# A change to a kernel

A Trainium2 kernel in Tile. Each change is traced through the code before it is run; then its result is given, and at the end why.

## The inputs

From the reference program:

~~~python
D_MODEL = 1024
BATCH = 1
SEQ = 256
DEPTH = 1
DEC_BATCH = 1
DEC_SEQ = 1024
PAST_LEN = 128
RET_HEADS = 4
RET_DK = 256
RET_DV = 256
RET_QK_W = RET_HEADS * RET_DK
RET_V_W = RET_HEADS * RET_DV
RET_CHUNK = 128
ROPE_BASE = 10000.0
POOL_WINDOWS = (2, 4, 8, 16)
POOL_GROUPS = 4
POOL_GW = 256
POOL_W = POOL_GROUPS * POOL_GW
MEM_TOKENS = 256
MEM_HEADS = 4
MEM_HD = 256
MEM_W = MEM_HEADS * MEM_HD
N_BRANCH = 3
D_FF = 2816
CONV_W = 3
EPS = 1e-6
IN_SPLITS = (RET_QK_W, 2 * RET_QK_W, 2 * RET_QK_W + RET_V_W, 2 * RET_QK_W + 2 * RET_V_W,
             2 * RET_QK_W + 2 * RET_V_W + POOL_W, 2 * RET_QK_W + 2 * RET_V_W + POOL_W + MEM_W)
IN_COLS = 2 * RET_QK_W + 2 * RET_V_W + POOL_W + MEM_W + N_BRANCH * D_MODEL
kernel_name = "hybrid_retention_pool_memory_encoder"
_drawn_inputs = setup_inputs
def setup_inputs(seed: int = 0) -> dict:
    key = jax.random.key(seed)
    ks = jax.random.split(key, 26)
    f32 = jnp.float32
    def nrm(k, shape, scale):
        return jax.random.normal(k, shape, f32) * scale
    def gain(k, shape):
        return 1.0 + 0.05 * jax.random.normal(k, shape, f32)
    decay_base = jnp.log(2.0 ** (5.0 + jnp.arange(RET_HEADS, dtype=f32)) - 1.0)
    L = DEPTH
    return {
        "x_prompt": nrm(ks[0], (BATCH, SEQ, D_MODEL), 1.0),
        "x_sample": nrm(ks[1], (DEC_BATCH, DEC_SEQ, D_MODEL), 1.0),
        "mem_prompt": nrm(ks[2], (BATCH, MEM_TOKENS, D_MODEL), 1.0),
        "mem_sample": nrm(ks[3], (DEC_BATCH, MEM_TOKENS, D_MODEL), 1.0),
        "g_mix_pre": gain(ks[4], (L, D_MODEL)),
        "g_mix_post": gain(ks[5], (L, D_MODEL)),
        "g_mem": gain(ks[6], (L, D_MODEL)),
        "w_in": nrm(ks[7], (L, D_MODEL, IN_COLS), D_MODEL ** -0.5),
        "decay_fwd": decay_base[None, :] + 0.1 * jax.random.normal(ks[8], (L, RET_HEADS), f32),
        "decay_bwd": decay_base[None, :] + 0.1 * jax.random.normal(ks[9], (L, RET_HEADS), f32),
        "ret_gn": gain(ks[10], (L, RET_V_W)),
        "w_ret_out": nrm(ks[11], (L, RET_V_W, D_MODEL), RET_V_W ** -0.5),
        "pool_w": nrm(ks[12], (L, POOL_GROUPS, POOL_GW, POOL_GW), POOL_GW ** -0.5),
        "pool_scale": gain(ks[13], (L, POOL_W)),
        "w_pool_out": nrm(ks[14], (L, POOL_W, D_MODEL), POOL_W ** -0.5),
        "w_mem_kv": nrm(ks[15], (L, D_MODEL, 2 * MEM_W), D_MODEL ** -0.5),
        "w_mem_out": nrm(ks[16], (L, MEM_W, D_MODEL), MEM_W ** -0.5),
        "w_o": nrm(ks[17], (L, D_MODEL, D_MODEL), D_MODEL ** -0.5),
        "g_ffn_pre": gain(ks[18], (L, D_MODEL)),
        "g_ffn_post": gain(ks[19], (L, D_MODEL)),
        "w_up": nrm(ks[20], (L, D_MODEL, 2 * D_FF), D_MODEL ** -0.5),
        "conv_w": nrm(ks[21], (L, CONV_W, 2 * D_FF), CONV_W ** -0.5),
        "conv_b": nrm(ks[22], (L, 2 * D_FF), 0.02),
        "w_down": nrm(ks[23], (L, D_FF, D_MODEL), D_FF ** -0.5),
    }
def setup_inputs(seed=0):
    import zlib
    import numpy as np
    out = dict(_drawn_inputs(seed))
    spreads = {}
    factors = {'g_mem': 8.0, 'conv_b': 3.553, 'ret_gn': 8.0, 'pool_scale': 8.0}
    for name, (base, spread) in spreads.items():
        noise = np.random.default_rng([zlib.crc32(name.encode()), seed]).standard_normal(out[name].shape)
        drawn = base * np.exp(spread * noise) if base else spread * noise
        out[name] = __import__('jax').numpy.asarray(drawn.astype(out[name].dtype))
    for name, factor in factors.items():
        out[name] = (out[name] * factor).astype(out[name].dtype)
    return out
~~~

## The kernel

This version passes the check below. Parts that the changes do not touch are left out, as marked.

~~~python
from contextlib import ExitStack
import concourse.bass as bass
import concourse.tile as tile
from concourse import mybir
from concourse._compat import with_exitstack
from concourse.masks import make_identity
F32 = mybir.dt.float32
F32R = mybir.dt.float32r
I32 = mybir.dt.int32
AF = mybir.ActivationFunctionType
ALU = mybir.AluOpType
AX = mybir.AxisListType
PSUM = bass.MemoryType.PSUM
DRAM = bass.MemoryType.DRAM
P = 128
D = 1024
TP = 256
TS = 1024
T = TP + TS
KC = D // P
NT = T // P
H = 4
HD = 256
MEM = 256
TM = 2 * MEM
C = 256
NCH = T // C
DFF = 2816
NF = DFF // P
# ... lines 30 to 32 left out
PAD = 16
PW = PAD + TP + PAD + TS + PAD
PCOLS = PW - 2 * PAD
SLOT = 2 * 2 * 642
PK = {}
_o = 0
for _n, _w in (("g_mix_pre", KC), ("g_mem", KC), ("g_ffn_pre", KC), ("ret_gn", KC), ("pool_scale", KC),
               ("conv_w", 2 * NF * 3), ("conv_b", 2 * NF), ("decay_fwd", H), ("decay_bwd", H)):
# ... lines 41 to 45 left out
for _n, _w in ([("ip1", 2), ("cm1j", 2), ("cmi", 2), ("j", 2)]
               + [(f"s{w}", w // 2) for w in WINDOWS] + [(f"e{w}", w // 2 - 1) for w in WINDOWS]):
    KCN[_n] = (_o, _w)
    _o += _w
KC_W = _o
class Weights:
    RAW, RING = 2, 4
    def __init__(self, nc, pool, srcs):
        self.nc, self.pool, self.srcs = nc, pool, srcs
# ... lines 55 to 60 stand in the diff
            self.nc.sync.dma_start(out=t, in_=self.srcs[self.n_load])
            self.raw[self.n_load] = t
            self.n_load += 1
    def split(self):
        if not self.can_split():
            return
        if self.n_split >= self.n_load:
            self.load()
        h = self.pool.tile([P, 1024], F32R, tag="wh", name="wh", bufs=self.RING)
        l = self.pool.tile([P, 1024], F32R, tag="wl", name="wl", bufs=self.RING)
        self.split_to(h[:], l[:])
        self.hl[self.n_split - 1] = (h, l)
# ... lines 73 to 79 stand in the diff
        self.load()
        self.split()
    def take(self, n=1):
        self.n_done = self.n_taken
        while self.n_split < self.n_taken + n:
            self.split()
        out = [self.hl.pop(self.n_taken + i) for i in range(n)]
        self.n_taken += n
        while self.n_split < self.n_taken + 2 and self.can_split():
            self.split()
        return out
    def can_split(self):
        return self.n_split < min(self.limit, self.load_limit, self.n_done + self.RING)
@with_exitstack
def encoder(ctx: ExitStack, tc: tile.TileContext, a: dict):
# ... lines 95 to 101 stand in the diff
    def slot(shape, dt=F32R):
        n = slots["n"]
        slots["n"] += 1
        pool, tag, bufs = (big, "b", 8) if n % 10 < 8 else (slots["bx"], "bx", 2)
        t = pool.tile([P, SLOT], dt, tag=tag, name=tag, bufs=bufs)
        size = 1
        for s in shape:
            size *= s
        v = t[:, 0:size]
        names = "abcd"[:len(shape)]
        if len(shape) > 1:
            v = v.rearrange(f"p ({' '.join(names)}) -> p {' '.join(names)}",
                            **{k: s for k, s in zip(names[1:], shape[1:])})
        return v
    def hilo(src, hi, lo, scale=None):
        if scale is None:
            nc.scalar.activation(hi, src, AF.Copy)
            nc.vector.tensor_tensor(out=lo, in0=src, in1=hi.bitcast(F32), op=ALU.subtract)
        else:
            nc.scalar.activation(hi, src, AF.Copy, scale=scale)
            nc.vector.scalar_tensor_tensor(out=lo, in0=src, scalar=scale, in1=hi.bitcast(F32),
                                           op0=ALU.mult, op1=ALU.subtract)
    def mm3(out, ah, al, bh, bl, first, last):
        nc.tensor.matmul(out, ah, bh, start=first, stop=False)
        nc.tensor.matmul(out, ah, bl, start=False, stop=False)
        nc.tensor.matmul(out, al, bh, start=False, stop=last)
    def rsqrt(pool, v, n, mul):
# ... lines 129 to 131 left out
        nc.vector.tensor_scalar(out=x, in0=v, scalar1=mul, scalar2=EPS, op0=ALU.mult, op1=ALU.add)
        nc.vector.tensor_scalar(out=y[:].bitcast(I32), in0=x[:].bitcast(I32), scalar1=1, scalar2=None,
                                op0=ALU.logical_shift_right)
        nc.vector.tensor_scalar(out=y[:].bitcast(I32), in0=y[:].bitcast(I32), scalar1=-1.0,
                                scalar2=float(0x5F3759DF), op0=ALU.mult, op1=ALU.add)
        for _ in range(3):
            nc.vector.tensor_tensor(out=t, in0=y[:], in1=y[:], op=ALU.mult)
            nc.vector.scalar_tensor_tensor(out=t, in0=t[:], scalar=-0.5, in1=x[:], op0=ALU.mult, op1=ALU.mult)
            nc.vector.scalar_tensor_tensor(out=y, in0=t[:], scalar=1.5, in1=y[:], op0=ALU.add, op1=ALU.mult)
        return y
    def rsqrt_act(pool, v, between=None):
# ... lines 143 to 151 left out
        nc.vector.scalar_tensor_tensor(out=y, in0=t[:], scalar=1.5, in1=y[:], op0=ALU.add, op1=ALU.mult)
        return y
    w_in = a["w_in"]
    srcs = [a["w_kv"][i] for i in range(16)]
    srcs += [w_in[40 + i] for i in range(8)]
    srcs += [w_in[16 + i] for i in range(8)]
    for h in range(H):
        srcs += [w_in[32 + 2 * h], w_in[33 + 2 * h], w_in[2 * h], w_in[2 * h + 1]]
    srcs += [w_in[8 + i] for i in range(8)]
    srcs += [w_in[24 + i] for i in range(8)]
    srcs += [w_in[48 + i] for i in range(24)]
    srcs += [a["w_mem_out"][i] for i in range(8)]
# ... lines 164 to 175 stand in the diff
    warm = const.tile([P, 1], F32, name="warm")
    nc.scalar.activation(warm, ident[:, 0:1], AF.Exp)
    pk = const.tile([P, PK_W], F32, name="pk")
    kc = const.tile([P, KC_W], F32, name="kc")
    def col(name, i=0, n=1):
        o, _ = PK[name]
        return pk[:, o + i:o + i + n]
    def kcol(name):
        o, w = KCN[name]
        return kc[:, o:o + w]
    km_d = [dram.tile([P, 2, TM], F32, name=f"km{h}") for h in range(H)]
    vm_d = [dram.tile([P, 4, HD], F32, name=f"vm{h}") for h in range(H)]
    q_d = [dram.tile([P, NCH, 2, C], F32, name=f"qd{h}") for h in range(H)]
    k_d = [dram.tile([P, NCH, 2, C], F32, name=f"kd{h}") for h in range(H)]
    v_d = [dram.tile([P, NCH, 2, HD], F32, name=f"vd{h}") for h in range(H)]
    g_d = [dram.tile([P, 2, T], F32, name=f"gd{h}") for h in range(H)]
    st_d = [dram.tile([P, 6, 2, HD], F32, name=f"std{h}") for h in range(H)]
    om_d = [dram.tile([P, 2, T], F32, name=f"omd{h}") for h in range(H)]
    yp_d = [dram.tile([P, 2, T], F32, name=f"ypd{h}") for h in range(H)]
    yr_d = [dram.tile([P, 2, T], F32, name=f"yrd{h}") for h in range(H)]
# ... lines 196 to 201 stand in the diff
        for g in list(bg) if step else ():
            try:
                next(g)
            except StopIteration:
                bg.remove(g)
    def drain():
        while bg:
            tick()
    zs = ExitStack()
    ps_mm = zs.enter_context(tc.tile_pool(name="ps_mm", bufs=4, space=PSUM))
    ps_ch = zs.enter_context(tc.tile_pool(name="ps_ch", bufs=4, space=PSUM))
    ds = ExitStack()
    dec = ds.enter_context(tc.tile_pool(name="dec", bufs=1))
# ... lines 215 to 230 left out
    p0 = ExitStack()
    s0 = p0.enter_context(tc.tile_pool(name="s0", bufs=1))
    nc.sync.dma_start(out=pk, in_=a["pk"])
    memT = []
    for c2 in range(4):
        t = s0.tile([P, 2, 2, TM], F32R, name=f"memT{c2}")
        for e in range(2):
            r = s0.tile([P, TM], F32, tag="mtr", name="mtr", bufs=4)
            nc.sync.dma_start(out=r, in_=a["memT"][:, 2 * c2 + e, :])
            if c2 == 0 and e == 0:
                ws.load()
            hilo(r[:], t[:, e, 0, :], t[:, e, 1, :], col("g_mem", 2 * c2 + e))
            memT.append(t[:, e])
            if c2 == 0 and e == 0:
                ws.split()
    mss = s0.tile([P, 4], F32, name="mss")
    mrb = s0.tile([P, TM], F32, name="mrb")
    xss = s0.tile([P, NT], F32, name="xss")
    def load_x(src, n=D, eng=nc.gpsimd):
        r = s0.tile([P, T], F32, tag="xr", name="xr", bufs=4)
        eng.dma_start(out=r[:, 0:n], in_=src)
# ... lines 252 to 265 left out
    def x_stats():
        rs = {i: load_x(a["x"][i]) for i in range(2)}
# ... lines 268 to 288 left out
        def scale(c):
# ... lines 290 to 348 left out
    with tc.tile_pool(name="st0", bufs=3) as stp:
# ... lines 350 to 370 left out
        for h in range(H):
            w2 = ws.take(2)
            for j in range(2):
                b = mmb(2, HD)
                for i in range(2):
                    ts = slice((2 * j + i) * P, (2 * j + i + 1) * P)
                    for c in range(KC):
                        wh, wl = (w[:, (c % 4) * HD:(c % 4 + 1) * HD] for w in w2[c // 4])
                        mm3(b[:, i, :], memT[c][:, 0, ts], memT[c][:, 1, ts], wh, wl, c == 0, c == KC - 1)
                o = stp.tile([P, TM], F32, tag="st", name="st")
                for i in range(2):
                    nc.scalar.activation(o[:, i * HD:(i + 1) * HD], b[:, i, :], AF.Copy,
                                         scale=mrs[:, 2 * j + i:2 * j + i + 1])
# ... lines 384 to 388 left out
    def fm_groups(wh, wl, src, groups=GROUPS):
        for o, n in groups:
            b = mmb(n)
            for c in range(KC):
                cs = slice(c * P, (c + 1) * P)
                mm3(b, wh[:, cs], wl[:, cs], src[c][:, 0, o:o + n], src[c][:, 1, o:o + n], c == 0, c == KC - 1)
            yield o, n, b
    def fm_kouter(wh, wl, src):
        bs = [mmb(n) for _, n in GROUPS]
        for c in range(KC):
            cs = slice(c * P, (c + 1) * P)
# ... lines 400 to 406 left out
    def mem_chain():
# ... lines 408 to 429 left out
        def scores(n):
# ... lines 431 to 433 left out
            for i in range(2):
                for d in range(2):
                    ts = slice(i * P, (i + 1) * P)
# ... lines 437 to 472 left out
        for _ in range(4):
# ... lines 474 to 476 left out
        while 0 not in mq:
# ... lines 478 to 515 left out
    for h in range(H):
        w2 = ws.take(2)
        for j in range(NCH):
            b = mmb(2, HD)
            for i in range(2):
                ts = slice((2 * j + i) * P, (2 * j + i + 1) * P)
                for c in range(KC):
                    wh, wl = (w[:, (c % 4) * HD:(c % 4 + 1) * HD] for w in w2[c // 4])
# ... lines 524 to 535 left out
    def pool_chain():
        pieces = ((PAD, 0, TP), (PAD + TP + PAD, TP, TS))
        for g, w in enumerate(WINDOWS):
# ... lines 539 to 544 left out
            for c in range(2):
# ... lines 546 to 548 left out
                cur, lo, hi = x, PAD - 8, PW - PAD + 7
                step = 1
                while step < w:
# ... lines 552 to 556 left out
                    else:
                        k = step // 2
                        lo, hi = lo + k, hi - k
# ... lines 560 to 600 left out
        (wh, wl), = ws.take()
# ... lines 602 to 613 left out
    def rotary_unit(dst):
        w2 = ws.take(2)
        for (o, n, b1), (_, _, b2) in zip(fm_groups(*w2[0], hT), fm_groups(*w2[1], hT)):
# ... lines 617 to 635 left out
    def state_chain(sp):
# ... lines 637 to 639 left out
        def load(n):
            if n < len(jobs):
                h, c = jobs[n]
                kr[n] = sp.tile([P, 2, C], F32, tag="k1", name="k1", bufs=2)
                vr[n] = sp.tile([P, 2, HD], F32, tag="v1", name="v1", bufs=2)
                nc.sync.dma_start(out=kr[n], in_=k_d[h][:, c])
                nc.sync.dma_start(out=vr[n], in_=v_d[h][:, c])
# ... lines 647 to 661 left out
        def product(n):
            h, c = jobs[n]
            k, (drs, v) = kt.pop(n), vt.pop(n)
            lo, hi = drs[0], drs[-1] + 1
            bs = [chb(hi - lo, HD) for _ in range(2)]
            for d in range(2):
                ds = slice(d * P, (d + 1) * P)
                for i in range(2):
                    mm3(bs[d], k[:, 0, i, ds], k[:, 1, i, ds], v[:, 0, i, lo:hi, :], v[:, 1, i, lo:hi, :],
                        i == 0, i == 1)
            for dr in drs:
                cd = cdec[:, dr * H + h:dr * H + h + 1]
                s = sp.tile([P, 2, HD], F32, tag=f"sb{c}" if dr else "sf", name="s", bufs=1 if dr else 2)
                for d in range(2):
                    b = bs[d][:, dr - lo, :]
                    if dr or c == 1:
                        nc.scalar.activation(s[:, d, :], b, AF.Copy)
                    else:
                        nc.vector.scalar_tensor_tensor(out=s[:, d, :], in0=sf[h][:, d, :], scalar=cd, in1=b,
                                                       op0=ALU.mult, op1=ALU.add)
                if dr == 0:
                    sf[h] = s
                    nc.gpsimd.dma_start(out=st_d[h][:, c - 1], in_=s[:])
                else:
                    sb[c] = s
                    if c == NCH - 1:
                        nc.gpsimd.dma_start(out=st_d[h][:, 5], in_=s[:])
                        for c2 in (NCH - 2, NCH - 3):
                            nc.vector.scalar_tensor_tensor(out=sb[c2], in0=sb[c2 + 1][:], scalar=cd, in1=sb[c2][:],
                                                           op0=ALU.mult, op1=ALU.add)
                            nc.gpsimd.dma_start(out=st_d[h][:, 3 + c2 - 2], in_=sb[c2][:])
        load(0)
        load(1)
        for _ in range(4):
# ... lines 696 to 703 left out
    with tc.tile_pool(name="rgp", bufs=1) as rp:
# ... lines 705 to 716 left out
    def ret_chain(rp):
        jobs = [(h, c) for h in range(H) for c in range(NCH)]
        raw, qkv, st, sts, yn = {}, {}, {}, {}, {}
        def sides(c):
            return ([0] if c > 1 else []) + ([1] if 0 < c < NCH - 1 else [])
        def load(n):
            if n >= len(jobs):
                return
            h, c = jobs[n]
            r = raw[n] = {}
            for nm, src in (("q", q_d[h][:, c]), ("k", k_d[h][:, c]), ("v", v_d[h][:, c])):
                r[nm] = rp.tile([P, 2, C], F32, tag=f"{nm}r", name="qkvr")
                nc.sync.dma_start(out=r[nm], in_=src)
            r["g"] = rp.tile([P, 2, C], F32, tag="gr", name="gr", bufs=3)
            nc.sync.dma_start(out=r["g"], in_=g_d[h][:, :, c * C:(c + 1) * C])
# ... lines 732 to 739 left out
        def split(n):
# ... lines 741 to 743 left out
            for nm in ("k", "q", "v"):
                q[nm] = rp.tile([P, 2, 2, C], F32R, tag=f"{nm}hl", name="qkvhl", bufs=1 if nm == "k" else 2)
# ... lines 746 to 762 left out
        def output(n):
# ... lines 764 to 766 left out
            for i in range(2):
                ts = slice(i * P, (i + 1) * P)
# ... lines 769 to 771 left out
            src = bi
            drs = sides(c)
            if drs:
                s = sts.pop(n)
                lo, hi = drs[0], drs[-1] + 1
                nc.scalar.activation(y, bi, AF.Copy)
                src = y
                for i in range(2):
                    ts = slice(i * P, (i + 1) * P)
# ... lines 781 to 790 left out
            for i in range(2):
                nc.vector.bn_stats(out=bs[:, i, :], in_=src[:, i, :])
                nc.vector.bn_aggr(out=ag[:, i, :], in_=bs[:, i, :])
            rs = rsqrt(rp, ag[:, :, 1], 2, 1.0)
            for i in range(2):
                nc.vector.tensor_scalar(out=y[:, i, :], in0=src[:, i, :], scalar1=ag[:, i, 0:1],
                                        scalar2=rs[:, i:i + 1], op0=ALU.subtract, op1=ALU.mult)
        def transp(n):
            h, c = jobs[n]
            y = yn.pop(n)
# ... lines 801 to 805 left out
            nc.vector.tensor_tensor(out=o, in0=b, in1=raw.pop(n)["g"][:], op=ALU.mult)
            nc.gpsimd.dma_start(out=yr_d[h][:, :, c * C:(c + 1) * C], in_=o[:])
        load(0)
# ... lines 809 to 812 left out
        load(1)
        yield
        for n in range(len(jobs)):
# ... lines 816 to 822 left out
            load(n + 2)
# ... lines 824 to 826 left out
    def gate_unit(m, pool, step):
        (wh, wl), = ws.take()
        for o, n, b in fm_groups(wh, wl, hT):
            gate_out(m, pool, o, n, b)
            tick(step and (n == 512 or m == 0))
    def gate_out(m, pool, o, n, b):
        y = pool.tile([P, 512], F32, tag="gate", name="gate", bufs=3) if pool else stile(n)
        nc.scalar.activation(y[:, 0:n], b, AF.Sigmoid)
        nc.gpsimd.dma_start(out=gate_d[m][:, o:o + n], in_=y[:, 0:n])
    rs_ = ExitStack()
    rp = rs_.enter_context(tc.tile_pool(name="rtp", bufs=1))
    bg.append(ret_chain(rp))
    m = 0
    while bg:
        gate_unit(m, rp, True)
# ... lines 842 to 848 stand in the diff
    acc = [accp.tile([P, T], F32, name=f"acc{i}") for i in range(KC)]
    def xtile():
        return op.tile([P, D], F32, tag="x", name="x", bufs=3)
    def stile(n):
        if n == 512:
            return op.tile([P, 512], F32, tag="h2s", name="h2s", bufs=2)
        return op.tile([P, 256], F32, tag="gate256", name="gate256")
    def load_branch(src, cs):
        out = []
        for c in cs:
            s = slot([2, T])
            for o in (0, T // 2):
                r = xtile()
                nc.sync.dma_start(out=r[:, 0:T // 2], in_=src[c // 2][:, c % 2, o:o + T // 2])
                hilo(r[:, 0:T // 2], s[:, 0, o:o + T // 2], s[:, 1, o:o + T // 2])
            out.append(s)
        return out
    def load_wo(n):
        out = []
        while ws.n_split < wo_at:
            ws.split()
        for _ in range(n):
            s = slot([2, D])
            if ws.n_split >= ws.n_load:
                ws.load()
            ws.split_to(s[:, 0, :], s[:, 1, :])
            out.append(s)
        return out
    def gain(src):
        t = op.tile([P, D], F32, tag="gpost", name="gpost")
        nc.sync.dma_start(out=t, in_=src.to_broadcast([P, D]))
# ... lines 880 to 882 left out
    for c in range(2, KC):
        nc.sync.dma_start(out=acc[c], in_=om_d[c // 2][:, c % 2, :])
    while m < 23:
        gate_unit(m, None, False)
        m += 1
    (wh, wl), = ws.take()
    groups = fm_kouter(wh, wl, hT)
    for c in range(2, KC):
        s = slot([2, T])
        hilo(acc[c][:], s[:, 0, :], s[:, 1, :])
        nxt.append(s)
    for o, n, b in groups:
        gate_out(23, None, o, n, b)
        ws.tick()
    zs.close()
    ps_f = ctx.enter_context(tc.tile_pool(name="ps_f", bufs=8, space=PSUM))
    ps_mm = ps_f
    def merge(br, m, o, n, b, gt):
        if br == 2:
            nc.vector.tensor_tensor(out=acc[m][:, o:o + n], in0=b, in1=gt[:, 0:n], op=ALU.mult)
        else:
            nc.vector.tensor_tensor(out=gt[:, 0:n], in0=b, in1=gt[:, 0:n], op=ALU.mult)
            nc.vector.tensor_tensor(out=acc[m][:, o:o + n], in0=acc[m][:, o:o + n], in1=gt[:, 0:n], op=ALU.add)
    def load_gate(br, m, o, n):
        gt = stile(n)
        nc.sync.dma_start(out=gt[:, 0:n], in_=gate_d[br * 8 + m][:, o:o + n])
        return gt
    for bi, (br, _) in enumerate(branches):
        bT = nxt
        for m in range(KC):
            (wh, wl), = ws.take()
            if m in (0, KC - 1):
                gts = [load_gate(br, m, o, n) for o, n in GROUPS]
                groups = fm_kouter(wh, wl, bT)
                if m:
                    if br:
                        nxt += load_branch(branches[bi + 1][1], range(2, KC))
                    else:
                        wo += load_wo(KC - 4)
                        late = list(zip(groups, gts))
                        groups = ()
                for (o, n, b), gt in zip(groups, gts):
                    merge(br, m, o, n, b, gt)
                    ws.tick()
            else:
                gts = [load_gate(br, m, *GROUPS[0]), None, load_gate(br, m, *GROUPS[2])]
                for i, (o, n, b) in enumerate(fm_groups(wh, wl, bT)):
                    if i == 0:
                        gts[1] = load_gate(br, m, *GROUPS[1])
                    merge(br, m, o, n, b, gts[i])
                    ws.tick()
            if m == KC - 3:
                if br:
                    nxt = load_branch(branches[bi + 1][1], range(2))
                else:
                    wo = load_wo(2)
# ... lines 939 to 945 stand in the diff
        ss = op.tile([P, 3], F32, tag="ss", name="ss", bufs=2)
        for i in range(2):
            nc.vector.tensor_tensor(out=u[:, i * 512:(i + 1) * 512], in0=bs[i], in1=gpost[:, i * 512:(i + 1) * 512],
                                    op=ALU.mult)
            nc.scalar.activation(bs[i], bs[i], AF.Square, scale=D ** -0.5, accum_out=ss[:, i:i + 1])
        yield
        nc.vector.scalar_tensor_tensor(out=ss[:, 0:1], in0=ss[:, 0:1], scalar=EPS, in1=ss[:, 1:2],
                                       op0=ALU.add, op1=ALU.add)
        rs = rsqrt_act(op, ss[:, 0:1])
        yield
        nc.vector.scalar_tensor_tensor(out=x, in0=u[:], scalar=rs[:, 0:1], in1=x[:], op0=ALU.mult, op1=ALU.add)
        nc.gpsimd.dma_start(out=x2_d[t][:], in_=x[:])
        yield
        nc.scalar.activation(v, x[:], AF.Square, scale=D ** -0.5, accum_out=ss[:, 2:3])
        yield
        nc.vector.tensor_scalar(out=ss[:, 2:3], in0=ss[:, 2:3], scalar1=EPS, scalar2=None, op0=ALU.add)
        r2 = rsqrt_act(op, ss[:, 2:3])
        yield
        nc.vector.tensor_scalar(out=v, in0=x[:], scalar1=r2[:, 0:1], scalar2=None, op0=ALU.mult)
        yield
        yield
        for hf in range(2):
            b = fbank()[:].rearrange("p (a b) -> p a b", b=P)
            for i in range(4):
                c = 4 * hf + i
                nc.tensor.transpose(b[:, i, :], v[:, c * P:(c + 1) * P], ident[:])
# ... lines 972 to 990 stand in the diff
    def acc_split(n):
        if n < len(order):
            t, c = order[n]
            l = lh[n] = lp.tile([P, 2, P], F32R, tag="lh", name="lh", bufs=LA + 1)
            hilo(acc[c][:, t * P:(t + 1) * P], l[:, 0, :], l[:, 1, :])
    def step():
        for g in list(bg):
            try:
                next(g)
            except StopIteration:
                bg.remove(g)
    def late_merge(i):
        (o, n, b), gt = late[i]
        merge(0, KC - 1, o, n, b, gt)
# ... lines 1005 to 1012 stand in the diff
        acc_split(n + LA)
        l = lh.pop(n)
        for i in range(2):
            cs = slice(i * 512, (i + 1) * 512)
            mm3(bs[i], l[:, 0, :], l[:, 1, :], wo[c][:, 0, cs], wo[c][:, 1, cs], c == 0, c == KC - 1)
        step()
        if c == KC - 2:
            x = xtile()
            nc.sync.dma_start(out=x, in_=a["x"][t])
        if t == 0:
            if c in (0, 1):
                late_merge(c + 1)
# ... lines 1025 to 1067 stand in the diff
    def last_gain(i, hf, b, res):
        cs = slice(hf * 512, (hf + 1) * 512)
        nc.vector.tensor_tensor(out=res[i][:, cs], in0=b, in1=gpost2[0][:, cs], op=ALU.mult)
    def close_tile(t, res, rs, x):
        for h in range(2):
            cs = slice(h * 512, (h + 1) * 512)
            nc.vector.scalar_tensor_tensor(out=res[:, cs], in0=res[:, cs], scalar=rs, in1=x[:, cs],
                                           op0=ALU.mult, op1=ALU.add)
            (nc.sync if h == 0 else nc.scalar if t == NT - 1 else nc.gpsimd).dma_start(out=a["out"][t][:, cs], in_=res[:, cs])
    def load_x2(t):
        x = xtile()
        nc.sync.dma_start(out=x, in_=x2_d[t][:])
        return x
    def close_first(res, ss):
        yield
        nc.vector.tensor_tensor(out=ss[:, 0, :], in0=ss[:, 0, :], in1=ss[:, 1, :], op=ALU.add)
        rs = rsqrt(fp, ss[:, 0, :], 5, 1.0)
        xs = {0: load_x2(0)}
        yield
        for i in range(5):
            if i < 4:
# ... lines 1089 to 1143 stand in the diff
            mm3(bs[i], gl[:, 0, ts], gl[:, 1, ts], w[0][:, cs], w[1][:, cs], k == 0, k == NF - 1)
        for n in range(2 * NF):
            if n == NF:
                for i in range(5):
                    last_half(i, 0, bs[i], res, ss)
                    last_gain(i, 0, bs[i], res)
                bs = [fbank()[:] for _ in range(5)]
            if n % 2 == 0 and n < last:
# ... lines 1152 to 1178 stand in the diff
            else:
                v = ss[:, 0, i:i + 1]
                nc.vector.scalar_tensor_tensor(out=v, in0=v, scalar=EPS, in1=ss[:, 1, i:i + 1],
                                               op0=ALU.add, op1=ALU.add)
                rs = rsqrt_act(fp, v, lambda: last_gain(i, 1, bs[i], res))
                close_tile(5 + i, res[i], rs[:, 0:1], xs.pop(0))
                if i + 3 < 5:
                    xs.append(load_x2(5 + i + 3))
        if hb == 0:
            bg.append(close_first(res, ss))
# ... lines 1189 to 1195 left out
def _prepare(i, np):
# ... lines 1197 to 1202 left out
    fm = lambda v: v.reshape(-1, P).T
    cw = i["conv_w"][0]
    pk = np.concatenate([
        fm(i["g_mix_pre"][0]), fm(i["g_mem"][0]), fm(i["g_ffn_pre"][0]), fm(i["ret_gn"][0]), fm(i["pool_scale"][0]),
        cw.reshape(3, 2 * NF, P).transpose(2, 1, 0).reshape(P, -1), fm(i["conv_b"][0]),
        np.broadcast_to(i["decay_fwd"][0], (P, H)), np.broadcast_to(i["decay_bwd"][0], (P, H))], 1)
    up = _unit_fm(i["w_up"][0], np)
    dn = i["w_down"][0].reshape(NF // 2, 2, P, 2, 512).transpose(3, 0, 2, 1, 4).reshape(NF, P, 1024)
    d = {
        "x": x.reshape(NT, P, D),
        "xT": x.T.reshape(KC, P, T).transpose(1, 0, 2),
        "mem": mem.reshape(4, P, D).transpose(1, 0, 2),
        "memT": mem.T.reshape(KC, P, TM).transpose(1, 0, 2),
        "w_in": np.concatenate([_unit_fm(w_in[:, :2048], np), _unit_tm(w_in[:, 2048:3072], np),
                                _unit_fm(w_in[:, 3072:], np)], 0),
        "w_kv": np.concatenate([_unit_fm(kv[:, :D], np), _unit_tm(kv[:, D:], np)], 0),
# ... lines 1219 to 1221 left out
        "w_o": i["w_o"][0].reshape(KC, P, D),
        "w_up": up,
# ... lines 1224 to 1226 left out
        "g_mix_post": i["g_mix_post"].reshape(1, D),
# ... lines 1228 to 1230 left out
    pos = np.concatenate([p, p + P], 1)
# ... lines 1232 to 1260 left out
~~~

## The check

Each version is built for the chip and then run in the instruction-level simulator with its race detector on. The run must end, and the outputs must be finite and agree with the reference within bounds. A version can fail by a data race, a semaphore race, a deadlock, NaN or inf, wrong values, a read of memory that it has not written, or a refusal by the build. The simulator fills memory that was never written with NaN and refuses most reads of bytes that still belong to an earlier tile. Tile gives a tile its slot at its first write; tiles of one tag take their slots in the order in which the code first writes them, while other ready work may be reordered; a deadlock over slots is found when the kernel is built.

## Change 1, to the kernel above

~~~diff
--- before.py
+++ after.py
@@ -55,6 +55,7 @@
         self.raw, self.hl = {}, {}
         self.n_load = self.n_split = self.n_taken = self.n_done = 0
         self.limit = self.load_limit = len(srcs)
+        self.shared = False
     def load(self):
         if self.n_load < self.load_limit and self.n_load < self.n_split + self.RAW:
             t = self.pool.tile([P, 1024], F32, tag="wr", name="wr", bufs=self.RAW)
@@ -73,7 +74,8 @@
     def split_to(self, h, l):
         r = self.raw.pop(self.n_split)
         self.nc.scalar.activation(h, r[:], AF.Copy)
-        self.nc.vector.tensor_tensor(out=l, in0=r[:], in1=h.bitcast(F32), op=ALU.subtract)
+        eng = self.nc.gpsimd if self.shared and self.n_split % 2 else self.nc.vector
+        eng.tensor_tensor(out=l, in0=r[:], in1=h.bitcast(F32), op=ALU.subtract)
         self.n_split += 1
         self.load()
     def tick(self):
@@ -95,7 +97,7 @@
     nc = tc.nc
     const = ctx.enter_context(tc.tile_pool(name="const", bufs=1))
     dram = ctx.enter_context(tc.tile_pool(name="scratch", bufs=1, space=DRAM))
-    wpool = ctx.enter_context(tc.tile_pool(name="w", bufs=1))
+    wpool = ctx.enter_context(tc.tile_pool(name="w", bufs=1, side="right"))
     big = ctx.enter_context(tc.tile_pool(name="big", bufs=1))
     ctx.enter_context(tc.manual_schedule())
     slots = {"n": 0, "bx": None}
@@ -164,12 +166,13 @@
     srcs += [a["w_pool_out"][i] for i in range(8)]
     srcs += [a["w_ret_out"][i] for i in range(8)]
     srcs += [a["w_o"][i] for i in range(8)]
+    for p in range(NF):
+        srcs += [a["w_up"][p], a["w_up"][NF + p]]
+    down_at = len(srcs)
     for _ in range(2):
-        for p in range(NF):
-            srcs += [a["w_up"][p], a["w_up"][NF + p]]
         srcs += [a["w_down"][i] for i in range(NF)]
     ws = Weights(nc, wpool, srcs)
-    wo_at = len(srcs) - 2 * 3 * NF - KC
+    wo_at = len(srcs) - 4 * NF - KC
     ws.limit = wo_at
     ident = const.tile([P, P], F32, name="ident")
     make_identity(nc, ident[:])
@@ -196,6 +199,7 @@
     gate_d = [dram.tile([P, T], F32, name=f"gtd{i}") for i in range(24)]
     x2_d = [dram.tile([P, D], F32, name=f"x2d{i}") for i in range(NT)]
     h2_d = dram.tile([P, KC, T], F32, name="h2d")
+    fg_d = [dram.tile([P, T], F32, name=f"fgd{i}") for i in range(NF)]
     bg = []
     def tick(step=True):
         ws.tick()
@@ -842,7 +846,9 @@
         m += 1
     rs_.close()
     ds.close()
-    slots["bx"] = ctx.enter_context(tc.tile_pool(name="bx", bufs=1))
+    rights = ExitStack()
+    slots["bx"] = rights.enter_context(tc.tile_pool(name="bx", bufs=1, side="right"))
+    lp = rights.enter_context(tc.tile_pool(name="lhs", bufs=1, side="right"))
     op = ctx.enter_context(tc.tile_pool(name="outp", bufs=1))
     accs = ExitStack()
     accp = accs.enter_context(tc.tile_pool(name="acc", bufs=1))
@@ -939,7 +945,7 @@
                     gpost = gain(a["g_mix_post"])
     def fbank():
         return ps_f.tile([P, 512], F32, tag="mm", name="f")
-    lp = accs.enter_context(tc.tile_pool(name="lhs", bufs=1))
+    finished = []
     def finish(t, bs, x):
         u = xtile()
         v = xtile()
@@ -972,19 +978,9 @@
             s = op.tile([P, 4, P], F32, tag="h2s", name="h2s", bufs=2)
             nc.scalar.activation(s, b, AF.Copy)
             nc.gpsimd.dma_start(out=h2_d[:, 4 * hf:4 * hf + 4, t * P:(t + 1) * P], in_=s[:])
-            yield
-    def h2_raw(c, base, r):
-        w = min(642, T - base)
-        nc.sync.dma_start(out=r[:, 0:w], in_=h2_d[:, c, base:base + w])
-        return r[:, 0:w], w
-    def h2_split(c, raw):
-        r, w = raw
-        if c % 2 == 0:
-            hx.append(slot([2, 2, 642]))
-        s = hx[c // 2]
-        hilo(r, s[:, c % 2, 0, 0:w], s[:, c % 2, 1, 0:w], col("g_ffn_pre", c))
-    def wraw():
-        return wpool.tile([P, 1024], F32, tag="wr", name="wr", bufs=Weights.RAW)
+            if hf:
+                finished.append(t)
+            yield
     LA = 3
     order = [(t, c) for t in range(NT) for c in range(KC)]
     lh = {}
@@ -1005,8 +1001,19 @@
     late_merge(0)
     for n in range(LA):
         acc_split(n)
-    hx = []
-    raw = {}
+    hps = ExitStack()
+    hp_p = None
+    h2p = None
+    def h2_prompt():
+        t = hp_p.tile([P, KC, 2, TP], F32R, name="h2p")
+        for k in range(2):
+            r = hp_p.tile([P, D], F32, tag="hr", name="hr", bufs=3)
+            rv = r[:].rearrange("p (a b) -> p a b", b=TP)
+            nc.sync.dma_start(out=rv, in_=h2_d[:, 4 * k:4 * k + 4, 0:TP])
+            for i in range(4):
+                c = 4 * k + i
+                hilo(rv[:, i, :], t[:, c, 0, :], t[:, c, 1, :], col("g_ffn_pre", c))
+        return t
     for n, (t, c) in enumerate(order):
         if c == 0:
             bs = [fbank()[:] for _ in range(2)]
@@ -1025,43 +1032,235 @@
             elif c in (2, 3):
                 wo += load_wo(1)
             elif c == 4:
-                ws.limit = len(srcs)
+                ws.limit = down_at
                 ws.n_taken = ws.n_done = ws.n_split
                 ws.load_limit = ws.n_split + 4
         if t > 1 and c == 2:
             ws.tick()
         if c == KC - 1:
             bg.append(finish(t, bs, x))
-        pos = (t - 7) * KC + c
-        sched = {6: 0, 8: 1, 10: 2, 12: 3, 18: 4, 19: 5, 21: 6, 22: 7}
-        if pos in (4, 5):
-            raw[pos - 4] = h2_raw(pos - 4, 0, wraw())
-        if pos in sched:
-            k = sched[pos]
-            h2_split(k, raw.pop(k))
-            if k + 2 < KC:
-                raw[k + 2] = h2_raw(k + 2, 0, wraw())
-    ws.load_limit = len(srcs)
-    accs.close()
-    fp = ctx.enter_context(tc.tile_pool(name="ffn", bufs=1))
+        if (t, c) == (NT - 1, KC - LA - 1):
+            accs.close()
+            hp_p = hps.enter_context(tc.tile_pool(name="hp", bufs=1, reuse_waits="tile"))
+            h2p = h2_prompt()
+    ws.load_limit = down_at
+    ws.shared = True
+    rights.close()
+    hcs = ExitStack()
+    hc = hcs.enter_context(tc.tile_pool(name="hc", bufs=1, side="right", reuse_waits="tile"))
+    HS = TS // 2
+    TERMS = ("B11", "T2", "B21", "T1", "T3", "B22", "T4")
+    hcx = {}
+    def h2_slots():
+        ts = [big.tile([P, SLOT], F32R, tag="b", name="b", bufs=8) for _ in range(8)]
+        tx = hc.tile([P, 16, HS], F32R, name="hc")
+        for j, nm in enumerate(TERMS):
+            for c in range(KC // 2):
+                for w in range(2):
+                    i = 8 * j + 2 * c + w
+                    hcx[nm, c, w] = ts[i // 5][:, (i % 5) * HS:(i % 5 + 1) * HS] if i < 40 else tx[:, i - 40, :]
+    def h2_terms():
+        lo, hi = slice(0, HS), slice(HS, TS)
+        h2_slots()
+        rs = {}
+        def load(c):
+            r = rs[c] = hp_p.tile([P, D], F32, tag="hr", name="hr", bufs=3)
+            nc.sync.dma_start(out=r, in_=h2_d[:, c, TP:T])
+        def put(nm, c, src):
+            hilo(src, hcx[nm, c, 0], hcx[nm, c, 1])
+        while len(finished) < NT:
+            yield
+        load(0)
+        load(4)
+        yield
+        for c in range(4):
+            for k in (c, c + 4):
+                nc.scalar.activation(rs[k], rs[k][:], AF.Copy, scale=col("g_ffn_pre", k))
+            r1, r2 = rs.pop(c), rs.pop(c + 4)
+            if c < 3:
+                load(c + 1)
+            yield
+            put("B11", c, r1[:, lo])
+            put("B21", c, r2[:, lo])
+            put("B22", c, r2[:, hi])
+            yield
+            yield
+            for o, x, y in ((r1[:, lo], r1[:, hi], r1[:, lo]), (r1[:, hi], r2[:, hi], r1[:, hi]),
+                            (r2[:, hi], r2[:, hi], r1[:, lo]), (r2[:, lo], r2[:, lo], r2[:, hi])):
+                nc.gpsimd.tensor_tensor(out=o, in0=x, in1=y, op=ALU.subtract)
+            yield
+            put("T1", c, r1[:, lo])
+            put("T3", c, r1[:, hi])
+            yield
+            put("T2", c, r2[:, hi])
+            put("T4", c, r2[:, lo])
+            if c < 3:
+                load(c + 5)
+            yield
+    bg.append(h2_terms())
+    def taps(z, src, n, i):
+        nc.vector.scalar_tensor_tensor(out=z[:, 1:n], in0=src[:, 0:n - 1], scalar=col("conv_w", i),
+                                       in1=z[:, 1:n], op0=ALU.mult, op1=ALU.add)
+        nc.vector.scalar_tensor_tensor(out=z[:, 0:n - 1], in0=src[:, 1:n], scalar=col("conv_w", i + 2),
+                                       in1=z[:, 0:n - 1], op0=ALU.mult, op1=ALU.add)
+    def centre(z, src, u, m):
+        nc.scalar.activation(z, src, AF.Identity, scale=col("conv_w", 3 * (u * NF + m) + 1),
+                             bias=col("conv_b", u * NF + m))
+    for m in range(NF):
+        w2 = ws.take(2)
+        zz = []
+        for u in range(2):
+            b = fbank()[:, 0:TP]
+            wh, wl = w2[u]
+            for c in range(KC):
+                cs = slice(c * P, (c + 1) * P)
+                mm3(b, wh[:, cs], wl[:, cs], h2p[:, c, 0, :], h2p[:, c, 1, :], c == 0, c == KC - 1)
+            z = hp_p.tile([P, TP], F32, tag=f"zp{u}", name="zp", bufs=2)
+            centre(z, b, u, m)
+            taps(z, b, TP, 3 * (u * NF + m))
+            zz.append(z)
+            ws.tick()
+            step()
+        nc.scalar.activation(zz[0], zz[0][:], AF.Gelu_apprx_tanh)
+        nc.gpsimd.tensor_tensor(out=zz[0], in0=zz[0][:], in1=zz[1][:], op=ALU.mult)
+        nc.gpsimd.dma_start(out=fg_d[m][:, 0:TP], in_=zz[0][:])
+    while bg:
+        step()
+    ws.shared = False
+    hps.close()
+    ups = ExitStack()
+    up = ups.enter_context(tc.tile_pool(name="up", bufs=1, reuse_waits="tile"))
+    qraw, qu = {}, {}
+    def quad_load(q):
+        if q < NF:
+            pool, tag = (wpool, "wr") if q % 2 == 0 else (up, "wr2")
+            qraw[q] = [pool.tile([P, 1024], F32, tag=tag, name=tag, bufs=2) for _ in range(2)]
+            for r, i in zip(qraw[q], (q, NF + q)):
+                nc.sync.dma_start(out=r, in_=a["w_up"][i])
+    def unit(src):
+        h = wpool.tile([P, 1024], F32R, tag="wh", name="wh", bufs=Weights.RING)
+        l = wpool.tile([P, 1024], F32R, tag="wl", name="wl", bufs=Weights.RING)
+        hilo(src, h[:], l[:])
+        return h, l
+    def half(h, l, k):
+        return h[:, k * 512:(k + 1) * 512], l[:, k * 512:(k + 1) * 512]
+    def quad_first(q):
+        if q >= NF:
+            return
+        r0, r1 = qraw[q]
+        h, l = unit(r0[:])
+        t = op.tile([P, 2, 512], F32R, tag="x", name="u4", bufs=3)
+        hilo(r1[:, 512:], t[:, 0, :], t[:, 1, :])
+        qu[q] = {"A11": half(h, l, 0), "A12": half(h, l, 1), "A22": (t[:, 0, :], t[:, 1, :])}
+    def quad_sums(q):
+        if q >= NF:
+            return
+        r0, r1 = qraw[q]
+        for o, x, y, f in ((r0[:, 0:512], r0[:, 0:512], r1[:, 0:512], ALU.subtract),
+                           (r1[:, 0:512], r1[:, 0:512], r1[:, 512:], ALU.add),
+                           (r1[:, 512:], r1[:, 512:], r0[:, 0:512], ALU.subtract),
+                           (r0[:, 512:], r0[:, 512:], r1[:, 512:], ALU.subtract)):
+            nc.gpsimd.tensor_tensor(out=o, in0=x, in1=y, op=f)
+    def quad_s12(q):
+        if q < NF:
+            h, l = unit(qraw[q][1][:])
+            qu[q].update(S1=half(h, l, 0), S2=half(h, l, 1))
+    def quad_s34(q):
+        if q < NF:
+            h, l = unit(qraw.pop(q)[0][:])
+            qu[q].update(S3=half(h, l, 0), S4=half(h, l, 1))
+    def product(b, w, nm, first, last):
+        for c in range(4):
+            cs = slice(c * P, (c + 1) * P)
+            for k, (x, y) in enumerate(((0, 0), (0, 1), (1, 0))):
+                nc.tensor.matmul(b, w[x][:, cs], hcx[nm, c, y], start=first and c == k == 0,
+                                 stop=last and c == 3 and k == 2, skip_group_check=True)
+    def uz():
+        return up.tile([P, TS], F32, tag="uz", name="uz", bufs=4)
+    def post(q, ug, uv):
+        zg = uz()
+        centre(zg, ug[:], 0, q)
+        taps(zg, ug, TS, 3 * q)
+        yield
+        nc.scalar.activation(zg, zg[:], AF.Gelu_apprx_tanh)
+        yield
+        zv = uz()
+        centre(zv, uv[:], 1, q)
+        yield
+        taps(zv, uv, TS, 3 * (NF + q))
+        yield
+        nc.gpsimd.tensor_tensor(out=zg, in0=zg[:], in1=zv[:], op=ALU.mult)
+        nc.gpsimd.dma_start(out=fg_d[q][:, TP:T], in_=zg[:])
+    def add(o, x, y):
+        nc.vector.tensor_tensor(out=o, in0=x, in1=y, op=ALU.add)
+    halves = (0, 640)
+    gsl = {}
+    def g_load(hb, k):
+        n = min(4, NF - 4 * k)
+        t = big.tile([P, SLOT], F32, tag="b", name="b", bufs=8)
+        for i in range(n):
+            v = t[:, i * 640:(i + 1) * 640]
+            nc.sync.dma_start(out=v, in_=fg_d[4 * k + i][:, halves[hb]:halves[hb] + 640])
+            gsl[hb, 4 * k + i] = v
+    quad_load(0)
+    quad_first(0)
+    quad_sums(0)
+    quad_s12(0)
+    quad_s34(0)
+    quad_load(1)
+    for q in range(NF):
+        u = qu.pop(q)
+        ba, bb, bc, bd = (fbank()[:] for _ in range(4))
+        final = q == NF - 1
+        if final:
+            ws.n_taken = ws.n_done = ws.n_split = ws.n_load = down_at
+            ws.load_limit = len(srcs)
+            ws.limit = down_at + 1
+        def room(n):
+            if final:
+                ws.limit = down_at + n
+                ws.tick()
+        product(ba, u["A11"], "B11", True, True)
+        us = up.tile([P, HS], F32, tag="us", name="us", bufs=2)
+        nc.scalar.activation(us, ba, AF.Copy)
+        quad_first(q + 1)
+        step()
+        product(bb, u["S2"], "T2", True, True)
+        add(us[:], bb, us[:])
+        quad_sums(q + 1)
+        step()
+        product(ba, u["A12"], "B21", False, True)
+        ug, uv = uz(), uz()
+        nc.scalar.activation(ug[:, 0:HS], ba, AF.Copy)
+        room(2)
+        step()
+        product(bc, u["S1"], "T1", True, True)
+        v = up.tile([P, HS], F32, tag="uv", name="uv", bufs=2)
+        add(v[:], bc, us[:])
+        quad_s12(q + 1)
+        room(3)
+        step()
+        product(bd, u["S3"], "T3", True, True)
+        add(uv[:, HS:TS], bd, v[:])
+        if final:
+            g_load(0, 0)
+        step()
+        product(bc, u["S4"], "B22", False, True)
+        add(ug[:, HS:TS], bc, us[:])
+        quad_s34(q + 1)
+        quad_load(q + 2)
+        room(4)
+        step()
+        product(bd, u["A22"], "T4", False, True)
+        add(uv[:, 0:HS], bd, us[:])
+        bg.append(post(q, ug, uv))
+    ws.limit = len(srcs)
+    while bg:
+        step()
+    ups.close()
+    hcs.close()
+    fp = ctx.enter_context(tc.tile_pool(name="ffn", bufs=1, reuse_waits="tile"))
     gpost2 = []
-    halves = (
-        (0, 0, ((0, 256, 0, 256), (256, 386, 256, 384))),
-        (638, 640, ((639, 322, 640, 320), (958, 322, 960, 320))),
-    )
-    def conv(b, s, n, o, m, u, first, last):
-        z = fp.tile([P, 384], F32, tag=f"z{u}", name="z", bufs=2)
-        wi = 3 * (u * NF + m)
-        ce = o - s
-        nc.scalar.activation(z[:, 0:n], b[:, ce:ce + n], AF.Identity, scale=col("conv_w", wi + 1),
-                             bias=col("conv_b", u * NF + m))
-        l = 1 if first else 0
-        nc.vector.scalar_tensor_tensor(out=z[:, l:n], in0=b[:, ce + l - 1:ce + n - 1], scalar=col("conv_w", wi),
-                                       in1=z[:, l:n], op0=ALU.mult, op1=ALU.add)
-        r = n - 1 if last else n
-        nc.vector.scalar_tensor_tensor(out=z[:, 0:r], in0=b[:, ce + 1:ce + 1 + r], scalar=col("conv_w", wi + 2),
-                                       in1=z[:, 0:r], op0=ALU.mult, op1=ALU.add)
-        return z
     def last_half(i, hf, b, res, ss):
         j = op.tile([P, 512], F32, tag="h2s", name="junk", bufs=2)
         nc.scalar.activation(j, b, AF.Square, scale=D ** -0.5, accum_out=ss[:, hf, i:i + 1])
@@ -1089,55 +1288,32 @@
                 xs[i + 1] = load_x2(i + 1)
             close_tile(i, res[i], rs[:, i:i + 1], xs.pop(i))
             yield
-    for hb, (base, tok0, groups) in enumerate(halves):
-        gs, gls = [], {}
+    NS = (NF + 3) // 4
+    loaded = {0: 1, 1: 0}
+    for hb in range(2):
+        gls = {}
         last = 2 * NF - (8 if hb else 0)
         def g_split(n):
             if n >= 2 * NF:
                 return
             if n < last:
                 g = fp.tile([P, 2, 640], F32R, tag="gl", name="gl", bufs=3)[:]
-            elif n % 2 == 0:
-                gls["pair"] = slot([2, 2, 640])
-                g = gls["pair"][:, 0]
             else:
-                g = gls["pair"][:, 1]
-            hilo(gs[n % NF], g[:, 0, :], g[:, 1, :])
+                if n % 2 == 0:
+                    pair = big.tile([P, SLOT], F32R, tag="b", name="b", bufs=8)
+                    gls["pair"] = pair[:, 0:2560].rearrange("p (a b c) -> p a b c", a=2, b=2)
+                g = gls["pair"][:, n % 2]
+            hilo(gsl[hb, n % NF], g[:, 0, :], g[:, 1, :])
             gls[n] = g
-        for m in range(NF):
-            if m % 4 == 0:
-                gt = slot([min(4, NF - m), 640], F32)
-            gs.append(gt[:, m % 4, :])
-            w2 = ws.take(2)
-            if m == NF - 1:
-                for k in range(2):
-                    g_split(k)
-            for s, wd, o, n in groups:
-                zz = []
-                for u in range(2):
-                    b = fbank()
-                    wh, wl = w2[u]
-                    so = s - base
-                    for c in range(KC):
-                        cs = slice(c * P, (c + 1) * P)
-                        x = hx[c // 2][:, c % 2]
-                        mm3(b[:, 0:wd], wh[:, cs], wl[:, cs], x[:, 0, so:so + wd], x[:, 1, so:so + wd],
-                            c == 0, c == KC - 1)
-                    zz.append(conv(b, s, n, o, m, u, o in (0, TP), o + n in (TP, T)))
-                    ws.tick()
-                nc.scalar.activation(zz[0][:, 0:n], zz[0][:, 0:n], AF.Gelu_apprx_tanh)
-                nc.vector.tensor_tensor(out=gs[m][:, o - tok0:o - tok0 + n], in0=zz[0][:, 0:n],
-                                        in1=zz[1][:, 0:n], op=ALU.mult)
-                step()
-        while bg:
-            step()
+        for k in range(2):
+            g_split(k)
         if hb == 0:
             gpost2.append(gain(a["g_ffn_post"]))
         ss = fp.tile([P, 2, 5], F32, tag="fss", name="fss", bufs=2)
         res = [fp.tile([P, D], F32, tag=f"res{i}", name="res") for i in range(5)]
         bs = [fbank()[:] for _ in range(5)]
         held = []
-        def product(i, n, w):
+        def partial(i, n, w):
             k, gl = n % NF, gls[n]
             ts = slice(i * P, (i + 1) * P)
             cs = slice((k % 2) * 512, (k % 2 + 1) * 512)
@@ -1152,27 +1328,26 @@
                 w, = ws.take()
             elif n == last:
                 held_w = ws.take((2 * NF - last) // 2)
+            while loaded[hb] < NS and loaded[hb] <= n // 4 + 1:
+                g_load(hb, loaded[hb])
+                loaded[hb] += 1
+            if hb == 0 and n > NF and n % 4 == 2 and loaded[1] < 2:
+                g_load(1, loaded[1])
+                loaded[1] += 1
             g_split(n + 2)
             if n < last:
                 for i in range(5):
-                    product(i, n, w)
+                    partial(i, n, w)
                 del gls[n]
             else:
                 held.append((n, held_w[(n - last) // 2]))
             ws.tick()
-            if hb == 0 and n >= 24 and n % 2 == 0:
-                k = (n - 24) // 2
-                if k == 0:
-                    hx = []
-                if 1 <= k <= KC:
-                    h2_split(k - 1, raw.pop(k - 1))
-                if k < KC:
-                    raw[k] = h2_raw(k, halves[1][0], xtile())
+            step()
         if hb:
             xs = [load_x2(5 + i) for i in range(3)]
         for i in range(5):
             for n, w in held:
-                product(i, n, w)
+                partial(i, n, w)
             last_half(i, 1, bs[i], res, ss)
             if not hb:
                 last_gain(i, 1, bs[i], res)
~~~

### Trace

**Step 1: hunks.**
- `Weights`: `shared` flag; odd splits may run their subtract on `gpsimd` (tags `wr`, `wh`, `wl`).
- `wpool` moves to the right side.
- `srcs` holds `w_up` once; `down_at` and `wo_at` change.
- New DRAM tiles `fg_d`.
- `bx` and `lhs` become right-side pools under `rights`; `finish` fills `finished`.
- `hp` replaces `acc` at tile 9; `h2_prompt` makes the prompt operand.
- `h2_terms` puts 56 half-rows into eight `b` tiles and `hc`.
- Prompt up loop, then a seven-product scheme over 22 quads (`up` pool, 4 banks each).
- The down projection reads `fg_d` through `g_load`; `product` becomes `partial`.

**Step 2: weight indices.** The list ends with 8 `w_o`, 44 up and 44 down units. `len(srcs) - 4 * NF - KC` subtracts 88 + 8, which is the first `w_o`. `load_wo` runs 2 + 4 + 1 + 1 = 8 times, so at `c == 4` `n_split` is the first up unit. Twenty-two `take(2)` calls reach `down_at`, and `load_limit = down_at` leaves no raw tile behind. Down: half 0 takes 22; half 1 takes 18 for n < 36, then `take(4)`: 44 in total. The counts agree.

**Step 3: pool order and space.** Left: const, big, outp, acc. Right: w, bx, lhs. Does `accs.close()` at (9, 4) come too early? There n = 76 and `acc_split(79)` has just run at the top, so no later read of `acc` exists; `lh` lives in the right pool. Late merges ended at tile 0.
Bytes beside const, big and outp: the mixing phase has acc 40960 + w 40960 + bx 20544 + lhs 4096 = 106560, the same set as before the change. Prompt phase: hp = 16384 + 12288 + 4096 = 32768, w 40960, hc 16·512·4 = 32768: 106496. Quad phase: up = wr2 8192 + uz 16384 + us 4096 + uv 4096 = 32768, the same 106496. It is 64 bytes below a total that fits.

**Step 4: `h2_prompt`.** It reads `h2_d` tokens 0 to 255, written by `finish(0)` and `finish(1)`, which are stepped to their end many tiles earlier. `hr` is 1024 floats = 4·256. Both halves fill c = 0..7 before the first matmul.

**Step 5: `h2_terms`.** `while len(finished) < NT` could spin, but `finish(9)` is ahead in `bg` and `step()` advances both; it appends at `hf` = 1 after the DMA. `hr` has 3 buffers: loads 0, 4, 1 fill them; `load(5)` is written after the last reads of rows 0 and 4; then 2, and so on. Three live at most. The eight `b` slots belonged to `wo` and older tiles, whose last matmuls are already issued. The index 8j + 2c + w runs 0..55; 0..39 lie five to a tile (2560 of 2568 columns), 40..55 in `hc`.

**Step 6: algebra of T.** With r1 = B11|B12 and r2 = B21|B22: r1lo = B12 − B11 = T1; r1hi = B22 − B12 = T3; r2hi = B22 − T1 = T2; r2lo = B21 − T2, the negative of the usual T4. B11, B21 and B22 are stored before the overwrite.

**Step 7: algebra of S.** r0lo = A11 − A21 = S3; r1lo = A21 + A22 = S1; r1hi = A22 − S3 = S2; r0hi = A12 − S2 = S4. `quad_first` copied A11, A12 and A22 earlier. `quad_s12` takes halves 0 and 1 of r1, `quad_s34` those of r0. These match.

**Step 8: outputs.** us = P1, then P1 + S2T2. ba gains A12·B21: C11. v = us + S1T1; uv hi = S3T3 + v = C22. bc gains S4·B22, plus us: C12. bd gains A22·(B21 − T2), plus us: C21, so the sign of step 6 is absorbed. ug is gate lo|hi and uv is value lo|hi.

**Step 9: PSUM.** `product(ba, ..., False, True)` adds after a first group stopped and was read. The Trainium skill's PSUM page says the stop flag leaves the bits set, and a start clears only its own bank. The interleaved starts hit bb, another bank. Tile orders the ScalarE read before the next write. Four banks a quad out of 8; every add has a single PSUM input.

**Step 10: slots in the quad loop.** `wh`/`wl`, 4: quad q holds three, `quad_first(q+1)` takes the fourth; `quad_s12(q+1)` follows A12's use, `quad_s34(q+1)` follows S1 and S2. `wr` alternates with `wr2`; `quad_load(q+2)` follows the pop of q.
`uz`, 4: first writes go ug0, uv0, zg0, ug1, zv0, uv1, zg1. Is zv0 blocked? It needs ug0, last read by `taps` in step one of quad 1. uv1 needs uv0, whose `taps` run in the fourth step, before the `add`. zg1 needs the slot of zv0 or zg0, whose last uses (the GpSimd multiply and the DMA) are issued in the fifth. A middle quad repeats this.
Last quad: `room(2)`, `room(3)` and `room(4)` each split once, after A12, S1 and S4 are used; a slot exists each time. `g_load(0, 0)` follows T3, when all `b` tiles are spent, since B22 and T4 sit in `hc`.

**Step 11: convolution.** `taps` skips column 0 for the left tap and n−1 for the right, and each sequence is whole (256, 1024), so no tile edge is missed. `centre` writes every column first. Weights 3m, 3m+1 and 3m+2 agree with the packing.

**Step 12: down phase.** Group k is loaded by n = 4(k−1) and split from n = 4k−2. Half 0 keeps 6 `b` tiles, with half 1's two at n = 26 and 30: 8. In half 1, pairs 36 and 38 take the two left; pair 40 needs group 0, last read by the split of 25. `gl` has three live with 3 buffers. `close_first` ends within the first steps of half 1, before `res` is rewritten at n = 22. `fg_d[21]` is written before `g_load(0, 5)`, as `while bg` drains.

**Step 13: operands.** GpSimd touches SBUF only, with F32 inputs and an F32R output in `split_to`; the Trainium skill does not say anything against that output. Its in-place sums stay within partitions. Gelu runs on ScalarE. The meanings of `reuse_waits` and `side` are not in the printed lines.

**Step 14: weighing.** No fault was found. The riskiest access is the `uz` ring across `post`, closed by the `taps` step preceding `add(uv[:, HS:TS], bd, v[:])`. What remains is the 64-byte margin, `reuse_waits` and rounding in the sums. The forecast is a pass.

Verdict before the run: it passes the check (chance of passing: 80 in 100).

### Result

The version passed the check. It also gave the right result on a Trainium2 chip.

## Why change 1 passed

A near version produced NaN or inf:

~~~text
NonfiniteError: h2d_151 has 16384 nan elements, 12.5%
~~~

From that version to this one:

~~~diff
--- before.py
+++ after.py
@@ -946,4 +946,5 @@
     def fbank():
         return ps_f.tile([P, 512], F32, tag="mm", name="f")
+    finished = []
     def finish(t, bs, x):
         u = xtile()
@@ -978,4 +979,6 @@
             nc.scalar.activation(s, b, AF.Copy)
             nc.gpsimd.dma_start(out=h2_d[:, 4 * hf:4 * hf + 4, t * P:(t + 1) * P], in_=s[:])
+            if hf:
+                finished.append(t)
             yield
     LA = 3
@@ -1066,4 +1069,6 @@
         def put(nm, c, src):
             hilo(src, hcx[nm, c, 0], hcx[nm, c, 1])
+        while len(finished) < NT:
+            yield
         load(0)
         load(4)
~~~

The easiest place to break is the read of `h2_d[:, c, TP:T]` in `h2_terms`. `finish(9)` joins `bg` at `c == KC - 1`, after that trip's `step()`, so none of it has been emitted when `bg.append(h2_terms())` runs. Its `h2_d` stores come in its eighth and ninth `next`. What keeps the order right is `while len(finished) < NT`: `finished.append(t)` follows the `hf` = 1 store, so `load(0)` and `load(4)` are emitted only after all ten tiles are stored.

The near version lacks these lines, and its first `step()` in the prompt loop emits both loads. `finish(8)`, earlier in `bg`, emits its last store in that same step. Only tile 9 is missing: 128 partitions by 128 tokens is 16384 elements, 12.5% of the 128 by 1024 that one load reads. Those are the numbers of the message. It names the tensor but not the load; `load(0)` is likely the one.

The rule comes from the code and the check: a read emitted before its writer has nothing to depend on, and unwritten memory is NaN. `h2_prompt` needs no such guard, because it reads only tiles 0 and 1, finished long before tile 9.

The trace in hindsight. Step 5 decided it, though only in part. It notes that `finish(9)` "is ahead in `bg`" and that "it appends at `hf` = 1 after the DMA", but it treats the loop as a possible spin. It never says that without the loop the loads would precede tile 9's stores. Step 14 names the `uz` ring as the riskiest access; that ring is sound, but the near version broke at `h2_d`. The byte totals, unit counts, product signs and slot orders recount correctly. Steps 13 and 14 left `reuse_waits`, `side`, the F32R output on GpSimd, the 64-byte margin and the rounding open; the passing check settles these for this kernel, and the correct chip run shows the result is right there too.

To carry over. When a generator in a stepped list reads a DRAM tile that other generators write, count the `next` calls up to the last writer's final store, and find the line that keeps the first load from being emitted before it.
